# mLSTM phase: finer hand-off of the transposed head result between PE, ACT, DVE and Pool, with a later output-gate load and a split filler matmul unit

A Trainium2 kernel in raw Bass, reviewed for correctness before it was run.

## The reference

~~~python
import jax, jax.numpy as jnp
from jax import lax
import numpy as np
D_MODEL = 1024
BATCH = 1
SEQ = 1024
DEPTH = 1
N_MEM = 256
ML_HEADS = 4
ML_DIM = 1024
ML_HEAD_DIM = ML_DIM // ML_HEADS
ML_CHUNK = 128
HG_EXPAND = 128
HG_DIM = 1024
HG_HEADS = HG_DIM // HG_EXPAND
HG_VDIM = HG_DIM // HG_HEADS
HG_CHUNK = 64
X_HEADS = 4
X_HEAD_DIM = D_MODEL // X_HEADS
D_FF = 2816
CONV_W = 3
EPS = 1e-6
IN_SPLITS = (2 * ML_DIM, ML_DIM, ML_DIM, 4 * ML_HEADS,
             HG_DIM, HG_DIM, HG_DIM, HG_DIM, HG_DIM,
             D_MODEL, D_MODEL)
IN_DIM = 4 * ML_DIM + 4 * ML_HEADS + 5 * HG_DIM + 2 * D_MODEL
kernel_name = "hybrid_mlstm_hgrn2_gated_merge_encoder"
def rmsnorm(x, g):
    xf = x.astype(jnp.float32)
    y = xf * lax.rsqrt(jnp.mean(xf * xf, axis=-1, keepdims=True) + EPS)
    return (y * g.astype(jnp.float32)).astype(x.dtype)
def dwconv(x, w, b):
    c = x.shape[-1]
    k = w.shape[0]
    y = lax.conv_general_dilated(x, w[:, None, :].astype(x.dtype), window_strides=(1,),
                                 padding=[(k // 2, k // 2)],
                                 dimension_numbers=('NWC', 'WIO', 'NWC'),
                                 feature_group_count=c)
    return y + b.astype(x.dtype)
def to_heads(t, h):
    b, s, c = t.shape
    return t.reshape(b, s, h, c // h).transpose(0, 2, 1, 3)
def head_rmsnorm(t, g):
    b, h, s, d = t.shape
    t = t.transpose(0, 2, 1, 3)
    y = t * lax.rsqrt(jnp.mean(t * t, axis=-1, keepdims=True) + EPS)
    return y.reshape(b, s, h * d) * g.astype(jnp.float32)
def split_cols(t, sizes):
    out, o = [], 0
    for n in sizes:
        out.append(t[..., o:o + n])
        o += n
    return out
def to_chunks(t, l):
    nc = t.shape[2] // l
    return jnp.moveaxis(t.reshape(t.shape[:2] + (nc, l) + t.shape[3:]), 2, 0)
def from_chunks(t):
    t = jnp.moveaxis(t, 0, 2)
    return t.reshape(t.shape[:2] + (t.shape[2] * t.shape[3],) + t.shape[4:])
def mlstm_scan(q, k, v, log_i, log_f):
    b_, h_, s_, d = q.shape
    l = ML_CHUNK
    causal = jnp.tril(jnp.ones((l, l), dtype=bool))
    def step(carry, inp):
        c_st, n_st, m_st = carry
        qc, kc, vc, ic, fc = inp
        bcum = jnp.cumsum(fc, axis=-1)
        log_d = jnp.where(causal, bcum[..., :, None] - bcum[..., None, :] + ic[..., None, :], -jnp.inf)
        m_inter = bcum + m_st[..., None]
        m_t = jnp.maximum(m_inter, jnp.max(log_d, axis=-1))
        dmat = jnp.exp(log_d - m_t[..., None])
        sc = jnp.einsum('bhtd,bhsd->bhts', qc, kc) * dmat
        w_inter = jnp.exp(m_inter - m_t)
        num = jnp.einsum('bhts,bhsv->bhtv', sc, vc) + w_inter[..., None] * jnp.einsum('bhtk,bhkv->bhtv', qc, c_st)
        den = jnp.sum(sc, axis=-1) + w_inter * jnp.einsum('bhtk,bhk->bht', qc, n_st)
        hc = num / jnp.maximum(jnp.abs(den), jnp.exp(-m_t))[..., None]
        g_end = bcum[..., -1]
        log_w = g_end[..., None] - bcum + ic
        m_new = jnp.maximum(g_end + m_st, jnp.max(log_w, axis=-1))
        wgt = jnp.exp(log_w - m_new[..., None])
        decay = jnp.exp(g_end + m_st - m_new)
        c_new = decay[..., None, None] * c_st + jnp.einsum('bhs,bhsk,bhsv->bhkv', wgt, kc, vc)
        n_new = decay[..., None] * n_st + jnp.einsum('bhs,bhsk->bhk', wgt, kc)
        return (c_new, n_new, m_new), hc
    init = (jnp.zeros((b_, h_, d, d), jnp.float32), jnp.zeros((b_, h_, d), jnp.float32),
            jnp.zeros((b_, h_), jnp.float32))
    xs = (to_chunks(q, l), to_chunks(k, l), to_chunks(v, l), to_chunks(log_i, l), to_chunks(log_f, l))
    _, hs = lax.scan(step, init, xs)
    return from_chunks(hs)
def hgrn2_scan(q, k, v, log_f):
    b_, h_, s_, dk = q.shape
    dv = v.shape[-1]
    l = HG_CHUNK
    causal = jnp.tril(jnp.ones((l, l), dtype=bool))[:, :, None]
    def step(s_st, inp):
        qc, kc, vc, fc = inp
        bcum = jnp.cumsum(fc, axis=-2)
        rel = bcum[:, :, :, None, :] - bcum[:, :, None, :, :]
        dec = jnp.exp(jnp.where(causal, rel, -jnp.inf))
        att = jnp.einsum('bhtk,bhtsk,bhsk->bhts', qc, dec, kc)
        oc = jnp.einsum('bhts,bhsv->bhtv', att, vc) + jnp.einsum('bhtk,bhkv->bhtv', qc * jnp.exp(bcum), s_st)
        b_end = bcum[:, :, -1]
        kd = kc * jnp.exp(b_end[:, :, None] - bcum)
        s_new = jnp.exp(b_end)[..., None] * s_st + jnp.einsum('bhsk,bhsv->bhkv', kd, vc)
        return s_new, oc
    init = jnp.zeros((b_, h_, dk, dv), jnp.float32)
    xs = (to_chunks(q, l), to_chunks(k, l), to_chunks(v, l), to_chunks(log_f, l))
    _, os_ = lax.scan(step, init, xs)
    return from_chunks(os_)
def flip(t):
    return jnp.flip(t, axis=2)
def setup_inputs(seed: int = 0) -> dict:
    key = jax.random.key(seed)
    ks = jax.random.split(key, 26)
    f32 = jnp.float32
    def nrm(k, shape, scale):
        return jax.random.normal(k, shape, f32) * scale
    def gain(k, shape):
        return 1.0 + 0.02 * jax.random.normal(k, shape, f32)
    fbias_mask = jnp.array([0.0, 1.0, 0.0, 1.0], f32)[:, None]
    ml_gate_b = (fbias_mask * jnp.linspace(3.0, 6.0, ML_HEADS, dtype=f32)[None, :])[None] \
        + nrm(ks[6], (DEPTH, 4, ML_HEADS), 0.1)
    return {
        "x": nrm(ks[0], (BATCH, SEQ, D_MODEL), 1.0),
        "mem": nrm(ks[1], (BATCH, N_MEM, D_MODEL), 1.0),
        "norm_mix_g": gain(ks[2], (DEPTH, D_MODEL)),
        "w_in": nrm(ks[3], (DEPTH, D_MODEL, IN_DIM), D_MODEL ** -0.5),
        "ml_conv_w": nrm(ks[4], (DEPTH, CONV_W, 2 * ML_DIM), CONV_W ** -0.5),
        "ml_conv_b": nrm(ks[5], (DEPTH, 2 * ML_DIM), 0.02),
        "ml_gate_b": ml_gate_b,
        "ml_norm_g": gain(ks[7], (DEPTH, ML_DIM)),
        "hg_lb": nrm(ks[8], (2, DEPTH + 1, HG_DIM), 0.1),
        "hg_norm_g": gain(ks[9], (DEPTH, HG_DIM)),
        "w_branch_m": nrm(ks[10], (DEPTH, ML_DIM, D_MODEL), ML_DIM ** -0.5),
        "w_branch_h": nrm(ks[11], (DEPTH, HG_DIM, D_MODEL), HG_DIM ** -0.5),
        "w_out": nrm(ks[12], (DEPTH, D_MODEL, D_MODEL), D_MODEL ** -0.5),
        "norm_x_g": gain(ks[13], (DEPTH, D_MODEL)),
        "norm_mem_g": gain(ks[14], (DEPTH, D_MODEL)),
        "w_q_x": nrm(ks[15], (DEPTH, D_MODEL, D_MODEL), D_MODEL ** -0.5),
        "w_kv_x": nrm(ks[16], (DEPTH, D_MODEL, 2 * D_MODEL), D_MODEL ** -0.5),
        "w_o_x": nrm(ks[17], (DEPTH, D_MODEL, D_MODEL), D_MODEL ** -0.5),
        "norm_ffn_g": gain(ks[18], (DEPTH, D_MODEL)),
        "w_up": nrm(ks[19], (DEPTH, D_MODEL, 2 * D_FF), D_MODEL ** -0.5),
        "ffn_conv_w": nrm(ks[20], (DEPTH, CONV_W, D_FF), CONV_W ** -0.5),
        "ffn_conv_b": nrm(ks[21], (DEPTH, D_FF), 0.02),
        "w_down": nrm(ks[22], (DEPTH, D_FF, D_MODEL), D_FF ** -0.5),
        "norm_final_g": gain(ks[23], (D_MODEL,)),
    }
def reference(x, mem, norm_mix_g, w_in, ml_conv_w, ml_conv_b, ml_gate_b, ml_norm_g, hg_lb,
              hg_norm_g, w_branch_m, w_branch_h, w_out, norm_x_g, norm_mem_g, w_q_x, w_kv_x,
              w_o_x, norm_ffn_g, w_up, ffn_conv_w, ffn_conv_b, w_down, norm_final_g):
    f32 = jnp.float32
    dt = x.dtype
    bsz, seq, _ = x.shape
    lb_all = jnp.cumsum(jax.nn.softmax(hg_lb.astype(f32), axis=1), axis=1)
    for l in range(DEPTH):
        z = rmsnorm(x, norm_mix_g[l])
        proj = z @ w_in[l]
        (ml_qk, ml_v, ml_o, ml_g, hg_q, hg_ff, hg_fb, hg_i, hg_g,
         gate_m, gate_h) = split_cols(proj, IN_SPLITS)
        qk = jax.nn.silu(dwconv(ml_qk, ml_conv_w[l], ml_conv_b[l]))
        q_m = to_heads(qk[..., :ML_DIM], ML_HEADS).astype(f32)
        k_m = to_heads(qk[..., ML_DIM:], ML_HEADS).astype(f32) * (ML_HEAD_DIM ** -0.5)
        v_m = to_heads(ml_v, ML_HEADS).astype(f32)
        gates = (ml_g.reshape(bsz, seq, 4, ML_HEADS) + ml_gate_b[l].astype(dt)).astype(f32)
        gates = gates.transpose(2, 0, 3, 1)
        h_fwd = mlstm_scan(q_m, k_m, v_m, gates[0], jax.nn.log_sigmoid(gates[1]))
        h_bwd = flip(mlstm_scan(flip(q_m), flip(k_m), flip(v_m), flip(gates[2]),
                                flip(jax.nn.log_sigmoid(gates[3]))))
        y_m = (head_rmsnorm(h_fwd + h_bwd, ml_norm_g[l]) * jax.nn.sigmoid(ml_o.astype(f32))).astype(dt)
        lb = lb_all[:, l].reshape(2, HG_HEADS, 1, HG_EXPAND)
        q_h = to_heads(jax.nn.silu(hg_q), HG_HEADS).astype(f32)
        v_h = to_heads(hg_i, HG_HEADS).astype(f32)
        f_fwd = lb[0] + (1.0 - lb[0]) * jax.nn.sigmoid(to_heads(hg_ff, HG_HEADS).astype(f32))
        f_bwd = lb[1] + (1.0 - lb[1]) * jax.nn.sigmoid(to_heads(hg_fb, HG_HEADS).astype(f32))
        o_fwd = hgrn2_scan(q_h, 1.0 - f_fwd, v_h, jnp.log(f_fwd))
        o_bwd = flip(hgrn2_scan(flip(q_h), flip(1.0 - f_bwd), flip(v_h), flip(jnp.log(f_bwd))))
        y_h = (head_rmsnorm(o_fwd + o_bwd, hg_norm_g[l]) * jax.nn.silu(hg_g.astype(f32))).astype(dt)
        merged = jax.nn.sigmoid(gate_m) * (y_m @ w_branch_m[l]) + jax.nn.sigmoid(gate_h) * (y_h @ w_branch_h[l])
        x = x + merged @ w_out[l]
        u = rmsnorm(x, norm_x_g[l])
        mn = rmsnorm(mem, norm_mem_g[l])
        q_x = (u @ w_q_x[l]).reshape(bsz, seq, X_HEADS, X_HEAD_DIM)
        kv = (mn @ w_kv_x[l]).reshape(bsz, N_MEM, 2, X_HEADS, X_HEAD_DIM)
        scores = jnp.einsum('bshd,bmhd->bhsm', q_x.astype(f32), kv[:, :, 0].astype(f32)) * (X_HEAD_DIM ** -0.5)
        probs = jax.nn.softmax(scores, axis=-1).astype(dt)
        att = jnp.einsum('bhsm,bmhd->bshd', probs, kv[:, :, 1]).reshape(bsz, seq, D_MODEL)
        x = x + att @ w_o_x[l]
        u = rmsnorm(x, norm_ffn_g[l])
        up = u @ w_up[l]
        a = dwconv(up[..., :D_FF], ffn_conv_w[l], ffn_conv_b[l])
        x = x + (jax.nn.gelu(a) * up[..., D_FF:]) @ w_down[l]
    return rmsnorm(x, norm_final_g)
_drawn_inputs = setup_inputs
def setup_inputs(seed=0):
    import zlib
    import numpy as np
    out = dict(_drawn_inputs(seed))
    spreads = {}
    factors = {'norm_mix_g': 3.933,
     'ml_conv_b': 64.0,
     'ml_norm_g': 21.671,
     'hg_lb': 8.0,
     'hg_norm_g': 8.0,
     'norm_x_g': 8.0,
     'norm_mem_g': 8.0,
     'norm_ffn_g': 14.424,
     'ffn_conv_b': 19.316,
     'norm_final_g': 8.441}
    for name, (base, spread) in spreads.items():
        noise = np.random.default_rng([zlib.crc32(name.encode()), seed]).standard_normal(out[name].shape)
        drawn = base * np.exp(spread * noise) if base else spread * noise
        out[name] = __import__('jax').numpy.asarray(drawn.astype(out[name].dtype))
    for name, factor in factors.items():
        out[name] = (out[name] * factor).astype(out[name].dtype)
    return out
~~~

## The kernel before

This version passed the check below.

Parts that the change does not touch are left out, as marked.

~~~python
from contextlib import ExitStack
import concourse.bass as bass
from concourse import mybir
ALU = mybir.AluOpType
ACT = mybir.ActivationFunctionType
F32 = mybir.dt.float32
F32R = mybir.dt.float32r
U8 = mybir.dt.uint8
AX_X = mybir.AxisListType.X
P = 128
D = 1024
T = 1024
M = 256
KT = D // P
NT = T // P
HALF = T // 2
BC = 256
FF = 2816
EPS = 1e-6
ML_HEADS, HG_HEADS, X_HEADS = 4, 8, 4
XN = 6
LEVELS = 7
ROWS = 36
BWD = 32
GATE_COL = 4096
HG_T_COL, HG_N_COL, MERGE_COL = 4112, 7184, 9232
# ... lines 27 to 40 left out
KV = 8
FIRST_UNITS = KV + 2
B_HGT = KV + 1
B_HGN = B_HGT + 12
B_ML = B_HGN + 8
B_GATE = B_ML + 16
B_BRANCH = B_GATE + 8
B_OUT = B_BRANCH + 8
B_Q = B_OUT + 4
B_O = B_Q + 4
B_FF = B_O + 4
NFF = FF // BC
FF_TURNS = (NFF - 3) // 2
# ... lines 54 to 68 left out
class Line:
    def __init__(self, eng, sem):
        self.eng, self.sem, self.n = eng, sem, 0
    def __call__(self, ins):
        self.n += 1
        ins.then_inc(self.sem, 1)
        self.eng.wait_ge(self.sem, self.n)
    def free(self, ins):
        self.n += 1
        ins.then_inc(self.sem, 1)
# ... lines 79 to 99 left out
def build(nc, A, out):
# ... lines 101 to 104 left out
    with ExitStack() as ctx:
        def sb(name, shape, dt=F32, c=ctx):
            return c.enter_context(nc.sbuf_tensor(name, shape, dt))
        def sem(name):
            return ctx.enter_context(nc.semaphore(name))
        def dram(name, shape):
            return nc.dram_tensor(name, shape, F32, kind="Internal").ap()
# ... lines 112 to 179 left out
        with ExitStack() as c:
# ... lines 181 to 183 left out
            Y = sb("Y", [P, 2, T], F32, c)
            tot = sb("tot", [P, 2 * (T - NT)], F32, c)
            X = sb("X", [P, 2, T], F32, c)
# ... lines 187 to 193 left out
        with ExitStack() as c:
# ... lines 195 to 206 left out
            C = sb("C", [P, 2, 2, BC + 1], F32, c)
# ... lines 208 to 218 left out
        with ExitStack() as c:
            acc = sb("acc", [P, NT, D], F32, c)
            with ExitStack() as c1:
                kx = sb("kx", [P, 8, M], F32, c1)
                vx = sb("vx", [P, 2, D], F32, c1)
                with ExitStack() as c2:
                    PT = sb("PT", [P, 2, T], F32, c2)
# ... lines 226 to 237 left out
        ps = ctx.enter_context(nc.psum_tensor("ps", [P, 8, 512], F32))
# ... lines 239 to 262 left out
        m_w_ld = [sem("m_w_ld%d" % k) for k in range(2)]
        m_og, m_y, m_yt, m_ytc, m_st, op_hi, op_lo, gt_ld0 = [
            sem(n) for n in ("m_og", "m_y", "m_yt", "m_ytc", "m_st", "op_hi", "op_lo", "gt_ld0")]
        gt_ld1, gt_sig, br_done, br_st0, br_st1, kx_ld, a_sc, a_mx = [
            sem(n) for n in ("gt_ld1", "gt_sig", "br_done", "br_st0", "br_st1", "kx_ld", "a_sc", "a_mx")]
# ... lines 268 to 362 left out
        def _(pool):
# ... lines 364 to 464 left out
                    pool.wait_ge(h_yt, HG_HEADS)
                    for k in range(2):
                        load_rows(wrow, 1, 0, k, m_w_ld[k])
            load_q(0)
            pool.wait_ge(st[0], 16 * 21)
            pool.wait_ge(st[1], 16 * 20)
            load_v(0)
            hg_pool(0, False)
            with pool.Fori(1, HG_HEADS - 1) as h:
                hg_pool(h, False)
            hg_pool(HG_HEADS - 1, True)
            pool.wait_ge(conv_st, 256)
            pool.wait_ge(h_y, HG_HEADS)
            pool.wait_ge(h_st, 128)
            pool.wait_ge(st[0], 16 * 29)
            pool.wait_ge(st[1], 16 * 28)
            def ml_pool(j, first, last=False):
                line.restart()
                pool.wait_ge(m_kn, j + 1)
                pool.wait_ge(m_sel, j + 1)
                for s in range(NT):
                    jump = NT - 1 - 2 * s
                    if s:
                        if s == 1:
                            pool.wait_ge(m_q_ld, j * 16 + 16)
                        if s in (1, NT // 2):
                            pool.wait_ge(m_w_ld[s // 4], j * 32 + 32)
                        if s >= 3:
                            pool.wait_ge(m_in, j * NT + s - 1)
                        pool.tensor_tensor(view(qw, s % 2 * 4 * P, [2 * P, 2], [P, 2], [1, P]),
                                           view(mq, s * P, [jump * P, 2], [T, 2], [1, P]),
                                           view(wrow, s * P, [T + jump * P, 2], [0, 2], [1, P]), ALU.mult).then_inc(m_qw, 1)
                    if s < NT - 1:
                        if s >= 2:
                            pool.wait_ge(m_ub, j * (NT - 1) + s - 1)
                        pool.tensor_tensor(kw[:, s % 2], view(kN, s * BC, [jump * BC, 2], [1, BC]),
                                           view(hcol, 2 * NT + 2 * s, [2 * jump + 1, 2], [0, BC]), ALU.mult).then_inc(m_kw, 1)
                    if s == 0:
                        if not first:
                            pool.wait_ge(m_st, j * 16)
                        pool.dma_start(mo[:], mN[:, ml_cols(j, 1)].rearrange("(c p) n -> p c n", p=P)).then_inc(m_o_ld, 16)
                        if not last:
                            pool.wait_ge(m_sc, j + 1)
                            load_mk(j + 1)
                        else:
                            pool.wait_ge(m_sc, ML_HEADS)
                            pool.wait_ge(h_st, 128)
                            pool.dma_start(mk[:], yT_d[D:D + BC, :].rearrange("(k p) t -> p k t", p=P)).then_inc(y_ld, 16)
                    if s == NT // 2 and not last:
                        pool.wait_ge(m_in, j * NT + NT // 2)
                        load_rows(Em, 0, j + 1, 0, m_e_ld[0])
                        pool.wait_ge(m_qw, j * (NT - 1) + NT // 2 - 1)
                        load_rows(wrow, 1, j + 1, 0, m_w_ld[0])
                if not last:
                    pool.wait_ge(m_qw, j * (NT - 1) + NT - 1)
                    load_mq(j + 1)
                    load_rows(wrow, 1, j + 1, 1, m_w_ld[1])
                    pool.wait_ge(m_in, j * NT + NT)
                    load_rows(Em, 0, j + 1, 1, m_e_ld[1])
                    load_mv(j + 1)
                pool.wait_ge(m_ss, j + 1)
                line(pool.tensor_tensor(rstd[:, 1], ss[:, 1], per_ml[:].to_broadcast([P, 8]), ALU.mult))
                line(pool.tensor_tensor(rstd[:, 1], rstd[:, 1], eps_col[:].to_broadcast([P, 8]), ALU.add))
                signal(pool, pool.tensor_tensor(rstd[:, 1], rstd[:, 1], negh[:].to_broadcast([P, 8]), ALU.pow), m_rs, j + 1)
            ml_pool(0, True)
            with pool.Fori(1, ML_HEADS - 1) as j:
                ml_pool(j, False)
            ml_pool(ML_HEADS - 1, False, True)
            def operand_loads(dst, src, tiles, loaded):
                for k in tiles:
                    pool.dma_start(dst[:, k], src[k * P:(k + 1) * P, :]).then_inc(loaded[k], 16)
            def gate_loads(q):
                j, kind, c = q // 4, 1 - q // 2 % 2, q % 2
                r = kind * D + j * BC + c * P
                pool.dma_start(gt[:, q % 2], mgT[r:r + P, :]).then_inc(gt_ld[q % 2], 16)
# ... lines 540 to 580 left out
        def _(act):
# ... lines 582 to 626 left out
            for w in range(2, len(NORM0)):
# ... lines 628 to 635 left out
                if w == 2:
                    act.wait_ge(col_tr, 1)
                    line.free(act.activation(colT[:, 0:112], ps[:, 3, 0:112], ACT.Copy))
                    signal(act, act.activation(colT[:, 112:200], ps[:, 3, P:P + 88], ACT.Copy), col_ready, 1)
            split_hi(Blk(KV + 1))
# ... lines 641 to 678 left out
            for b in range(2):
                ins = act.activation(qc[:, 12 * b:12 * b + 12],
                                     view(ps, (4 + b) * 512, [ROWS, 12], [BWD, 2], [1, 4]), ACT.Copy)
                line.free(ins)
            line(act.activation(decb[:].rearrange("p c d h -> p (c d h)"), ps[:, 6, 0:64], ACT.Copy))
            act.sem_inc(grow_act, 2)
# ... lines 685 to 790 left out
            def ml_act(j, step, last=False):
# ... lines 792 to 805 left out
                def squares(s):
                    act.wait_ge(m_hm, j * NT + s + 1)
                    for d, c in ((0, s), (1, NT - 1 - s)):
# ... lines 809 to 811 left out
                        elif d:
                            line(ins)
                        else:
                            line.free(ins)
                for s in range(NT - 1):
                    if s == 1:
                        split_hi(b[1])
                    if s == 5:
                        split_hi(b[1].ahead(1))
                    if s > NT // 2:
                        squares(s - 1)
                    if s < 6:
                        gate_unit(s)
                    if s == 3:
                        act.wait_ge(m_o_ld, j * 16 + 16)
                        signal(act, act.activation(mo[:], mo[:], ACT.Sigmoid), m_og, j + 1)
                    if s == NT // 2 and not last:
                        decay_exp(j + 1, 0)
                if last:
                    act.wait_ge(y_ld, 16)
                    act.wait_ge(m_kw, ML_HEADS * (NT - 1))
                    signal(act, act.activation(y_hi[:], mk[:], ACT.Copy), y_cut, 1)
                squares(NT - 2)
                squares(NT - 1)
                gate_unit(6)
                if not last:
                    token_keys(j + 1)
                    decay_exp(j + 1, 1)
                else:
                    gate_unit(7)
                    for p in range(2):
                        operand_hi(p, a_hi, a_raw, p + 2)
                act.wait_ge(m_yt, j + 1)
                staged = mo[:].rearrange("p c n -> p (c n)").rearrange("p (k t) -> p k t", k=2)
                for k in range(2):
                    o = (4 + 2 * k if last else 2 + 4 * k) * 512
                    ins = act.activation(staged[:, k], psw[:, o:o + D], ACT.Copy, scale=gcol[:, k:k + 1])
                    if k:
                        signal(act, ins, m_ytc, j + 1)
                    else:
                        line.free(ins)
                act.dma_start(yT_d[at(rowy, BC), :].rearrange("(k p) t -> p k t", p=P), staged).then_inc(m_st, 16)
                if not last:
                    gate_unit(7)
            token_keys(0)
            ml_act(0, 0)
            with act.Fori(1, ML_HEADS - 1) as j:
                ml_act(j, 2)
            ml_act(ML_HEADS - 1, 2, True)
            for p in range(2, KT):
                operand_hi(p, a_hi, a_raw, (p + 2) % KT)
            q = 0
            for n in range(8):
                split_hi(Blk(B_BRANCH + n + 1))
                if n == 0:
                    for k in range(KT):
                        operand_hi(KT + k, b_hi, b_raw)
                        if k == 1:
                            for u in range(4):
                                if u % 2 == 0:
                                    act.wait_ge(st[u // 2], 16 * (37 - u // 2))
                                unit_out(Blk(B_BRANCH), u)
                if n == 7:
                    for k in range(KT - 2):
                        operand_hi(2 * KT + k, a_hi, a_raw)
                for c in range(2):
                    act.wait_ge(gt_ld[q % 2], 16 * (q // 2 + 1))
                    signal(act, act.activation(gt[:, q % 2], gt[:, q % 2], ACT.Sigmoid), gt_sig, q + 1)
                    if n:
                        act.wait_ge(br_done, q - 1)
                        unit_out(Blk(B_BRANCH + n), 2 * c)
                        unit_out(Blk(B_BRANCH + n), 2 * c + 1)
                    if n % 2:
                        act.wait_ge(br_done, q + 1)
                    if n == 7:
                        signal(act, act.activation(a_hi[:, KT - 2 + c], mg[:, c], ACT.Copy), op_hi, 3 * KT - 1 + c)
                    elif n % 2:
                        r = (n // 2) * BC + c * P
# ... lines 890 to 993 left out
        def _(dve):
# ... lines 995 to 1035 left out
            for k in range(4):
                split_lo(Blk(B_HGT + k + 1))
                if k == 0:
                    dve.wait_ge(grow_ld, 64)
                    for d in range(2):
                        r = slice(BWD * d, BWD * d + 4)
                        line.free(dve.tensor_scalar(gi[r], gi[r], gate_bias[r, 0:1], None, ALU.add))
                        line(dve.tensor_scalar(gf[r], gf[r], gate_bias[r, 1:2], None, ALU.add))
                    signal(dve, dve.scalar_tensor_tensor(gw[:, 0], gf[:], -1.0, gf[:], ALU.mult, ALU.min), grow_dve, 1)
                if k == 1:
                    dve.wait_ge(grow_act, 1)
                    line(dve.scalar_tensor_tensor(gf[:], gf[:], 0.0, gw[:, 1], ALU.min, ALU.subtract))
                    F_, B_ = slice(0, 4), slice(BWD, BWD + 4)
                    line.free(dve.tensor_tensor_scan(gm[F_], gf[F_], gi[F_], 0.0, ALU.add, ALU.max))
                    line.free(dve.tensor_tensor_scan(gm[B_, ::-1], gf[B_, ::-1], gi[B_, ::-1], 0.0, ALU.add, ALU.max))
                    line.free(dve.tensor_tensor_scan(gbc[F_], greset[F_], gf[F_], 0.0, ALU.mult, ALU.add))
                    line(dve.tensor_tensor_scan(gbc[B_, ::-1], greset[B_, ::-1], gf[B_, ::-1], 0.0, ALU.mult, ALU.add))
                    line(dve.tensor_tensor(gi[:], gi[:], gbc[:], ALU.subtract))
                    line(dve.tensor_tensor(gbc[:], gbc[:], gm[:], ALU.subtract))
                    line.free(dve.tensor_copy(gms[F_, 1:NT], gm[F_, P - 1:T - P:P]))
                    line.free(dve.tensor_copy(gms[B_, 0:NT - 1], gm[B_, P::P]))
                    line.free(dve.tensor_copy(gre[F_], gbc[F_, P - 1::P]))
                    line(dve.tensor_copy(gre[B_], gbc[B_, 0::P]))
                    c3 = lambda a: a.rearrange("p (c t) -> p c t", c=NT)
                    bc = lambda a: a[:].rearrange("p (c o) -> p c o", o=1).to_broadcast([ROWS, NT, P])
                    line.free(dve.tensor_tensor(c3(gw[:, 0]), c3(gbc[:]), bc(gms), ALU.add))
                    line.free(dve.tensor_tensor(c3(gw[:, 2]), c3(gi[:]), bc(gre), ALU.add))
                    line.free(dve.tensor_scalar(gw[:, 1], gm[:], -1.0, None, ALU.mult))
                    signal(dve, dve.tensor_tensor(gdec[:], gre[:], gms[:], ALU.add), grow_dve, 2)
                if k == 2:
# ... lines 1066 to 1082 left out
            def hg_start(h):
                line.free(dve.tensor_copy(lb_h[:, 0], lb[:, :, at(h, 1)].rearrange("p d o -> p (d o)")))
                line(dve.tensor_copy(lb_h[:, 1], lb_rest[:, :, at(h, 1)].rearrange("p d o -> p (d o)")))
                dve.wait_ge(h_sgate, h + 1)
# ... lines 1087 to 1099 left out
            def head_cols(j):
                line.free(dve.tensor_copy(hcol[:], cols[:, 0:2, :, :, at(j, 1)].rearrange("p q c d o -> p q c (d o)")))
                signal(dve, dve.tensor_copy(hdec[:], decb[:, :, :, at(j, 1)].rearrange("p c d o -> p c (d o)")), m_sel, j + 1)
            def input_cols(j):
# ... lines 1104 to 1110 left out
            def hg_dve(h, step, last=False):
# ... lines 1112 to 1117 left out
                if step:
                    dve.wait_ge(h_ytc, h)
                line.free(dve.tensor_copy(gcol[:, 0:1], hg_g[:, at(h, 1)]))
                f2 = dve.snap(h * 2) if step else 0
                line.free(dve.tensor_copy(cw[:, :, 0:3].rearrange("p c w -> p w c"), mcw[:, :, at(f2, 2)]))
                line(dve.tensor_copy(cw[:, :, 3:4].rearrange("p c w -> p (c w)"), mcb[:, at(f2, 2)]))
                split_lo(bN)
# ... lines 1125 to 1160 left out
                U = lambda d, c: psw[:, 2048 + d * D + c * P:2048 + d * D + (c + 1) * P]
# ... lines 1162 to 1165 left out
                for k in range(1, NT - 1):
                    line.free(dve.scalar_tensor_tensor(Sall[:, 0, k + 1], Sall[:, 0, k], tot[:, o + NT + k:o + NT + k + 1], U(0, k), ALU.mult, ALU.add))
                    c = NT - 1 - k
                    ins = dve.scalar_tensor_tensor(Sall[:, 1, c - 1], Sall[:, 1, c], tot[:, o + c:o + c + 1], U(1, c), ALU.mult, ALU.add)
# ... lines 1170 to 1184 left out
                for c in range(NT):
                    ins = dve.scalar_tensor_tensor(qs[:, c * P:(c + 1) * P], psw[:, 2048 + c * P:2048 + (c + 1) * P], rstd[:, 1, c:c + 1],
                                                   gv[:, c], ALU.mult, ALU.mult)
                    if c < NT - 1:
                        line.free(ins)
                    else:
                        signal(dve, ins, h_y, h + 1)
# ... lines 1192 to 1207 left out
            def ml_dve(j, step, last=False):
                line.restart()
                b = [Blk(B_GATE, j, step), Blk(B_GATE + 1, j, step)]
                for h in range(2):
                    decayed_scores(j, h)
                if not step:
                    dve.wait_ge(h_st, 128)
                for s in range(NT):
                    g = j * NT + s
                    cf, cb = s, NT - 1 - s
                    step_c = 2 * (cb - cf) + 1
                    dve.wait_ge(m_in, g + 1)
                    raw_den = view(ps, 2 * 512 + BC, [512, 2])
                    line(dve.tensor_tensor(den[:, 0], raw_den, view(hcol, 2 * cf, [step_c, 2]), ALU.max))
                    line(dve.scalar_tensor_tensor(den[:, 0], raw_den, -1.0, den[:, 0], ALU.mult, ALU.max))
                    line(dve.reciprocal(den[:, 1], den[:, 0]))
                    for d, c in ((0, cf), (1, cb)):
                        if s < NT // 2:
                            ins = dve.tensor_scalar(Hm[:, c], ps[:, 2 + d, 0:BC], den[:, 1, d:d + 1], None, ALU.mult)
                        else:
                            ins = dve.scalar_tensor_tensor(Hm[:, c], ps[:, 2 + d, 0:BC], den[:, 1, d:d + 1], Hm[:, c], ALU.mult, ALU.add)
                        if d:
                            signal(dve, ins, m_hm, g + 1)
                        else:
                            line.free(ins)
                    if s < NT - 1:
                        for d, c, done in ((0, cf, m_uf), (1, cb, m_ub)):
                            dve.wait_ge(done, j * (NT - 1) + s + 1)
                            u = ps[:, 4 + 2 * d:6 + 2 * d, 0:BC + 1]
                            if s:
                                ins = dve.scalar_tensor_tensor(C[:, d], C[:, d], hdec[:, c, d:d + 1], u, ALU.mult, ALU.add)
                            else:
                                ins = dve.tensor_copy(C[:, d], u)
                            if d:
                                signal(dve, ins, m_c, j * (NT - 1) + s + 1)
                            else:
                                line.free(ins)
                    if s == 1:
                        split_lo(b[1])
                        if step:
                            dve.wait_ge(m_ytc, j)
                        f2 = dve.snap(j * 2) if step else 0
                        line(dve.tensor_copy(gcol[:], ml_g[:, at(f2, 2)]))
                    if s == NT // 2 and not last:
                        input_cols(j + 1)
                        decay_args(j + 1, 0)
                    if s == 5:
                        split_lo(b[1].ahead(1))
                if not last:
                    head_cols(j + 1)
                    decay_args(j + 1, 1)
                else:
                    dve.wait_ge(y_cut, 1)
                    signal(dve, dve.tensor_tensor(y_lo[:], mk[:], y_hi[:], ALU.subtract), y_sub, 1)
                dve.wait_ge(m_og, j + 1)
                dve.wait_ge(m_rs, j + 1)
                for c in range(NT):
                    ins = dve.scalar_tensor_tensor(Hm[:, c], Hm[:, c], rstd[:, 1, c:c + 1], mo[:, c], ALU.mult, ALU.mult)
                    if c < NT - 1:
                        line.free(ins)
                    else:
                        signal(dve, ins, m_y, j + 1)
            ml_dve(0, 0)
            with dve.Fori(1, ML_HEADS - 1) as j:
                ml_dve(j, 2)
            ml_dve(ML_HEADS - 1, 2, True)
            def operand_lo(o, hi, lo, loaded, k=None):
                k = o % KT if k is None else k
                dve.wait_ge(op_hi, o + 1)
                signal(dve, dve.tensor_tensor(lo[:, k], loaded[:, k], hi[:, k], ALU.subtract), op_lo, o + 1)
            for p in range(KT):
                operand_lo(p, a_hi, a_lo, a_raw, (p + 2) % KT)
            q = 0
            for n in range(8):
                split_lo(Blk(B_BRANCH + n + 1))
                if n == 0:
                    for k in range(KT):
                        operand_lo(KT + k, b_hi, b_lo, b_raw)
# ... lines 1286 to 1355 left out
            natural_add(B_O, 16)
            def down_adds(g, before, ks=range(16)):
                for k in ks:
                    dve.wait_ge(f_dn, g.times(16, k + 1 - 16 * before))
                    a = acc[:, k // 2, (k % 2) * HALF:(k % 2 + 1) * HALF]
                    signal(dve, dve.tensor_tensor(a, a, ps[:, 4 + k % 4], ALU.add), f_acc, g.times(16, k + 1 - 16 * before))
            def ff_dve(g, last=False):
                f = g.times(2)
                f = f if isinstance(f, int) else dve.snap(f)
                line.free(dve.tensor_copy(cw[:, :, 0:3].rearrange("p c w -> p w c"), fcw[:, :, at(f, 2)]))
                line(dve.tensor_copy(cw[:, :, 3:4].rearrange("p c w -> p (c w)"), fcb[:, at(f, 2)]))
                split_lo(g.up(1))
# ... lines 1368 to 1408 left out
        def _(pe):
# ... lines 1410 to 1414 left out
            W = (whi, wlo)
            def half_T(b, u, part, op, done=1):
                c, t = u // 2, u % 2
                if part == 0:
                    wait_bank(b, u)
                    if u == 0:
                        pe.wait_ge(w_lo, b.count())
                ks = range(4 * part, 4 * part + 4)
                for k in ks:
                    for q, (sw, mw) in enumerate(((0, 0), (0, 1), (1, 0))):
                        ins = pe.matmul(ps[:, u], W[sw][:, b.slot, k, c * P:(c + 1) * P], op[mw][:, k, t * HALF:(t + 1) * HALF],
                                        start=k == 0 and q == 0, stop=k == KT - 1 and q == 2)
                if part and done:
                    ins.then_inc(unit_done, done)
            def first_T(b, op, o0):
                pe.wait_ge(w_lo, b.count())
                for k in range(KT):
                    pe.wait_ge(op_lo, o0 + k + 1)
                    for u in range(4):
# ... lines 1434 to 1439 left out
                        if k == KT - 1:
                            ins.then_inc(unit_done, 1)
            def half_N(b, u, part, op, o0=None, ks=range(KT)):
                t = 2 * u + part
                if part == 0 and ks[0] == 0:
                    wait_bank(b, u)
                    if u == 0:
                        pe.wait_ge(w_lo, b.count())
                for k in ks:
                    if o0 is not None and u == part == 0:
                        pe.wait_ge(op_lo, o0 + k + 1)
                    for q, (sw, mw) in enumerate(((0, 0), (0, 1), (1, 0))):
                        ins = pe.matmul(ps[:, u, part * BC:(part + 1) * BC], op[sw][:, k, t * P:(t + 1) * P], W[mw][:, b.slot, k],
                                        start=k == 0 and q == 0, stop=k == KT - 1 and q == 2)
                if part and ks[-1] == KT - 1:
                    ins.then_inc(unit_done, 1)
            def whole(fn, b, op):
# ... lines 1457 to 1522 left out
            def hg_pe(h, step):
                bT, bN = Blk(B_ML, h, step), Blk(B_ML + 1, h, step)
                chunk = lambda t, c: t[:, c * P:(c + 1) * P]
                pair = lambda k, c: psw[:, 2048 + k * D + c * P:2048 + k * D + (c + 1) * P]
                fill = iter([(half_T, bT, u, p) for u in range(4) for p in range(2)] + [(half_N, bN, u, p) for u in range(4) for p in range(2)])
                def dense(n=1):
                    for _ in range(n):
                        f, b, u, p = next(fill)
                        f(b, u, p, opA)
                pe.wait_ge(h_ksum, h + 1)
# ... lines 1533 to 1537 left out
                ins.then_inc(h_lv, 1)
                dense()
                for l in range(LEVELS):
                    hh = 1 << l
# ... lines 1542 to 1552 left out
                    ins.then_inc(h_lv, 1)
                    dense()
                pe.wait_ge(h_updy, h * LEVELS + LEVELS)
                pe.wait_ge(h_upd, h * LEVELS + LEVELS)
                for d in range(2):
# ... lines 1558 to 1560 left out
                    ins.then_inc(h_kdt, 1)
                    dense()
                pe.wait_ge(h_vld, h * 32 + 32)
                for d in range(2):
# ... lines 1565 to 1567 left out
                    ins.then_inc(h_u, 1)
                dense(2)
                pe.wait_ge(h_s, h + 1)
                for c in range(NT):
# ... lines 1572 to 1576 left out
                    for k, (l_, r_) in enumerate(parts):
                        ins = pe.matmul(pair(0, c), l_, r_, start=k == 0, stop=k == len(parts) - 1)
                ins.then_inc(h_o, 1)
                dense(3)
                pe.wait_ge(h_y, h + 1)
                for c in range(NT):
                    ins = pe.transpose(pair(1, c), chunk(qs, c), ident[:])
                ins.then_inc(h_yt, 1)
                dense()
            hg_pe(0, 0)
            with pe.Fori(1, HG_HEADS) as h:
                hg_pe(h, 2)
            def ml_scores(j):
                pe.wait_ge(m_q_ld, j * 16 + 16)
                pe.wait_ge(m_kn, j + 1)
                for c in range(NT):
                    o = 2048 + c * P
                    for k in range(2):
                        ins = pe.matmul(psw[:, o:o + P], mk[:, k, c * P:(c + 1) * P], mq[:, k, c * P:(c + 1) * P], start=k == 0, stop=k == 1)
                ins.then_inc(m_sc, 1)
            def ml_keys(j):
                pe.wait_ge(m_k_ld, j * 16 + 16)
                for c in range(NT):
                    for k in range(2):
                        o = 2048 + c * BC + k * P
                        ins = pe.transpose(psw[:, o:o + P], mk[:, k, c * P:(c + 1) * P], ident[:])
                ins.then_inc(m_kt, 1)
            def result_T(j, banks):
                pe.wait_ge(m_y, j + 1)
                for k in range(2):
                    for c in range(NT):
                        o = banks[k] * 512 + c * P
                        ins = pe.transpose(psw[:, o:o + P], Hm[:, c, k * P:(k + 1) * P], ident[:])
                ins.then_inc(m_yt, 1)
            def ml_pe(j, step, last=False):
                b = [Blk(B_GATE, j, step), Blk(B_GATE + 1, j, step)]
                fill = iter([(b[k], u, p) for k in range(2) for u in range(4) for p in range(2)])
                def dense():
                    b_, u, part = next(fill)
                    c, t = u // 2, u % 2
                    if part == 0:
                        pe.wait_ge(ev_done, b_.unit(u - 2))
                        if u == 0:
                            pe.wait_ge(w_lo, b_.count())
                    for k in range(4 * part, 4 * part + 4):
                        for q, (sw, mw) in enumerate(((0, 0), (0, 1), (1, 0))):
                            ins = pe.matmul(ps[:, u % 2], W[sw][:, b_.slot, k, c * P:(c + 1) * P], opA[mw][:, k, t * HALF:(t + 1) * HALF],
                                            start=k == 0 and q == 0, stop=k == KT - 1 and q == 2)
                    if part:
                        ins.then_inc(unit_done, 1)
                if not step:
                    ml_keys(0)
                    dense()
                    ml_scores(0)
                    dense()
                    pe.wait_ge(ev_done, b[0].unit(-1))
                    pe.wait_ge(m_one, 1)
                pe.wait_ge(m_v_ld, j * 16 + 16)
                for s in range(NT):
                    g, u7 = j * NT + s, j * (NT - 1) + s
                    if s:
                        pe.wait_ge(m_qw, u7)
                        pe.wait_ge(m_c, u7)
                        pe.wait_ge(m_hm, g)
                        for d in range(2):
                            for k in range(2):
                                pe.matmul(ps[:, 2 + d, 0:BC + 1], qw[:, s % 2, d, k], C[:, d, k], start=k == 0, stop=False)
                    elif step:
                        pe.wait_ge(m_ytc, j)
                    if s in (0, NT // 2):
                        pe.wait_ge(m_p, j * 2 + s // 4 + 1)
                    for d, c in ((0, s), (1, NT - 1 - s)):
                        ins = pe.matmul(ps[:, 2 + d, 0:BC + 1], Em[:, d, c * P:(c + 1) * P], mv[:, c], start=s == 0, stop=True)
                    ins.then_inc(m_in, 1)
                    if s >= (1 if step else 3):
                        dense()
                    if s < NT - 1:
                        pe.wait_ge(m_kw, u7 + 1)
                        if s == 0:
                            pe.wait_ge(m_p, j * 2 + 2)
                        for d, c, done in ((0, s, m_uf), (1, NT - 1 - s, m_ub)):
                            for k in range(2):
                                ins = pe.matmul(ps[:, 4 + 2 * d + k, 0:BC + 1], kw[:, s % 2, d, k * P:(k + 1) * P], mv[:, c], start=True, stop=True)
                            ins.then_inc(done, 1)
                        dense()
                if not last:
                    ml_keys(j + 1)
                    dense()
                    ml_scores(j + 1)
                    result_T(j, (2, 6))
                dense()
                if last:
                    dense()
            pe.wait_ge(h_ytc, HG_HEADS)
            pe.wait_ge(h_y, HG_HEADS)
            ml_pe(0, 0)
            with pe.Fori(1, ML_HEADS - 1) as j:
                ml_pe(j, 2)
            ml_pe(ML_HEADS - 1, 2, True)
            def branch_first(b):
                pe.wait_ge(w_lo, b.count())
                pe.wait_ge(y_sub, 1)
                pe.wait_ge(m_hm, ML_HEADS * NT)
                for k in range(KT):
                    op = (y_hi, y_lo) if k < 2 else opA
                    if k == 2:
                        result_T(ML_HEADS - 1, (4, 6))
                    if k >= 2:
                        pe.wait_ge(op_lo, k - 1)
                    for u in (2, 3, 0, 1) if k == 0 else range(4):
                        if k == u == 0:
                            pe.wait_ge(ev_done, b.unit(-1))
                        c, t = u // 2, u % 2
                        for q, (sw, mw) in enumerate(((0, 0), (0, 1), (1, 0))):
                            ins = pe.matmul(ps[:, u], W[sw][:, b.slot, k, c * P:(c + 1) * P], op[mw][:, k, t * HALF:(t + 1) * HALF],
                                            start=k == 0 and q == 0, stop=k == KT - 1 and q == 2)
                        if k == KT - 1:
                            ins.then_inc(unit_done, 1)
                    if k == 1:
                        ins.then_inc(y_rd, 1)
            branch_first(Blk(B_BRANCH))
            first_T(Blk(B_BRANCH + 1), opB, KT)
            for n in range(2, 8):
                whole(half_T, Blk(B_BRANCH + n), opB if n % 2 else opA)
            def natural(b0, o0, w0):
                for part, ks in ((0, range(KT - 2)), (0, range(KT - 2, KT)), (1, range(KT))):
                    for u in range(4):
                        half_N(Blk(b0), u, part, opA, o0, ks)
                for n in range(1, 4):
                    for u in range(4):
                        for part in range(2):
                            half_N(Blk(b0 + n), u, part, opA)
                            if n == 3 and (u, part) >= (1, 1):
                                norm_tr(w0 + 2 * u + part - 3, na)
            natural(B_OUT, 2 * KT, 10)
            for j in range(X_HEADS):
                b = Blk(B_Q + j)
                if j == 0:
                    pe.wait_ge(n_lo, 14)
                    pe.wait_ge(w_lo, b.count())
                    for u in (0, 2, 1, 3):
                        if u == 1:
                            pe.wait_ge(n_lo, 18)
                        for part in range(2):
                            half_T(b, u, part, opA, (1, 2, 0, 1)[u])
                            if u == 0 or (u, part) == (2, 0):
                                norm_tr(15 + part + u, na)
                    pe.wait_ge(kx_ld, 32)
                fill = iter([(Blk(B_Q + j + 1), u, p) for u in range(4) for p in range(2)] if j + 1 < X_HEADS else [])
                def dense():
                    for f in fill:
                        half_T(*f, opA)
                        break
# ... lines 1730 to 1750 left out
                for t in range(NT):
                    r = NT * j + t
                    if t < NT - 1:
                        dense()
                    pe.wait_ge(a_nrm, r + 1)
                    if t >= 2:
# ... lines 1757 to 1772 left out
                ins.then_inc(a_att, 1)
                dense()
            natural(B_O, 3 * KT, 18)
            wd = [w_[:, :, :, :].rearrange("p s k n -> p s (k n)").rearrange("p s (k n) -> p s k n", k=2) for w_ in W]
            HH = (h_hi, h_lo)
# ... lines 1778 to 1821 left out
_INS = ["x", "mem", "norm_mix_g", "w_in", "ml_conv_w", "ml_conv_b", "ml_gate_b", "ml_norm_g", "hg_lb", "hg_norm_g",
# ... lines 1823 to 1841 left out
def kernel(**inputs):
# ... lines 1843 to 1848 left out
    aps = {n: nc.dram_tensor(f"in_{n}", a.shape, mybir.dt.from_np(a.dtype), kind="ExternalInput").ap()
           for n, a in arrays.items()}
    out = nc.dram_tensor("out_x", (1, T, D), F32, kind="ExternalOutput").ap()
# ... lines 1852 to 1855 left out
~~~

## The change

The change shortens the turn from one mLSTM head to the next. ACT announces each half of the transposed result as it leaves PSUM, so `m_ytc` counts two per head and PE can start the next head once the first half is out. Pool prepares the step-1 operands before it waits to refill `mo` and `mk`. The last filler unit is cut in two around `result_T`, so PE has dense work while it waits for `m_y`.

~~~diff
--- before.py
+++ after.py
@@ -498,9 +498,9 @@
                         if s >= 2:
                             pool.wait_ge(m_ub, j * (NT - 1) + s - 1)
                         pool.tensor_tensor(kw[:, s % 2], view(kN, s * BC, [jump * BC, 2], [1, BC]),
                                            view(hcol, 2 * NT + 2 * s, [2 * jump + 1, 2], [0, BC]), ALU.mult).then_inc(m_kw, 1)
-                    if s == 0:
+                    if s == 1:
                         if not first:
                             pool.wait_ge(m_st, j * 16)
                         pool.dma_start(mo[:], mN[:, ml_cols(j, 1)].rearrange("(c p) n -> p c n", p=P)).then_inc(m_o_ld, 16)
                         if not last:
@@ -845,12 +845,9 @@
                 staged = mo[:].rearrange("p c n -> p (c n)").rearrange("p (k t) -> p k t", k=2)
                 for k in range(2):
                     o = (4 + 2 * k if last else 2 + 4 * k) * 512
                     ins = act.activation(staged[:, k], psw[:, o:o + D], ACT.Copy, scale=gcol[:, k:k + 1])
-                    if k:
-                        signal(act, ins, m_ytc, j + 1)
-                    else:
-                        line.free(ins)
+                    signal(act, ins, m_ytc, j * 2 + 1 + k)
                 act.dma_start(yT_d[at(rowy, BC), :].rearrange("(k p) t -> p k t", p=P), staged).then_inc(m_st, 16)
                 if not last:
                     gate_unit(7)
             token_keys(0)
@@ -1244,9 +1241,9 @@
                                 line.free(ins)
                     if s == 1:
                         split_lo(b[1])
                         if step:
-                            dve.wait_ge(m_ytc, j)
+                            dve.wait_ge(m_ytc, j * 2)
                         f2 = dve.snap(j * 2) if step else 0
                         line(dve.tensor_copy(gcol[:], ml_g[:, at(f2, 2)]))
                     if s == NT // 2 and not last:
                         input_cols(j + 1)
@@ -1610,21 +1607,23 @@
                 ins.then_inc(m_yt, 1)
             def ml_pe(j, step, last=False):
                 b = [Blk(B_GATE, j, step), Blk(B_GATE + 1, j, step)]
                 fill = iter([(b[k], u, p) for k in range(2) for u in range(4) for p in range(2)])
-                def dense():
-                    b_, u, part = next(fill)
+                def piece(b_, u, part, ks):
                     c, t = u // 2, u % 2
-                    if part == 0:
+                    if ks[0] == 0:
                         pe.wait_ge(ev_done, b_.unit(u - 2))
                         if u == 0:
                             pe.wait_ge(w_lo, b_.count())
-                    for k in range(4 * part, 4 * part + 4):
+                    for k in ks:
                         for q, (sw, mw) in enumerate(((0, 0), (0, 1), (1, 0))):
                             ins = pe.matmul(ps[:, u % 2], W[sw][:, b_.slot, k, c * P:(c + 1) * P], opA[mw][:, k, t * HALF:(t + 1) * HALF],
                                             start=k == 0 and q == 0, stop=k == KT - 1 and q == 2)
-                    if part:
+                    if ks[-1] == KT - 1:
                         ins.then_inc(unit_done, 1)
+                def dense():
+                    b_, u, part = next(fill)
+                    piece(b_, u, part, range(4 * part, 4 * part + 4))
                 if not step:
                     ml_keys(0)
                     dense()
                     ml_scores(0)
@@ -1641,9 +1640,9 @@
                         for d in range(2):
                             for k in range(2):
                                 pe.matmul(ps[:, 2 + d, 0:BC + 1], qw[:, s % 2, d, k], C[:, d, k], start=k == 0, stop=False)
                     elif step:
-                        pe.wait_ge(m_ytc, j)
+                        pe.wait_ge(m_ytc, j * 2 - 1)
                     if s in (0, NT // 2):
                         pe.wait_ge(m_p, j * 2 + s // 4 + 1)
                     for d, c in ((0, s), (1, NT - 1 - s)):
                         ins = pe.matmul(ps[:, 2 + d, 0:BC + 1], Em[:, d, c * P:(c + 1) * P], mv[:, c], start=s == 0, stop=True)
@@ -1662,11 +1661,14 @@
                 if not last:
                     ml_keys(j + 1)
                     dense()
                     ml_scores(j + 1)
+                    rest = next(fill)
+                    piece(*rest, range(KT // 2, 3 * KT // 4))
                     result_T(j, (2, 6))
-                dense()
-                if last:
+                    piece(*rest, range(3 * KT // 4, KT))
+                else:
+                    dense()
                     dense()
             pe.wait_ge(h_ytc, HG_HEADS)
             pe.wait_ge(h_y, HG_HEADS)
             ml_pe(0, 0)
~~~

## The check

The check is the build for the chip, then a run in the instruction-level simulator with its race detector on. The run must end, and the outputs must be finite and agree with the reference within bounds. The ways it can end:

A. it passes
B. a data race: two accesses to the same memory (SBUF, PSUM or DRAM) that nothing orders, a PSUM bank conflict among them
C. a semaphore race: a wait that different increments can meet, or an increment or clear that is not ordered with a wait and can change what the wait sees
D. deadlock or hang: instructions wait on each other for ever, whether the build finds the cycle, the simulator stops, or the run times out
E. NaN or inf turns up in an output or on the way
F. wrong values: finite, but they differ from the reference by more than the check allows
G. a read of memory that was never written or still holds another tile's data, or an access out of bounds
H. the build refuses the kernel: no space, an operand or instruction that the hardware rules do not allow, or a check of the builder such as low-precision accumulation
I. the chip stops the program with an error

## The review, before the run

**PSUM banks 2, 3, 6 and 7 across the head boundary (highest risk).** `result_T(j, (2, 6))` puts half k=0 in banks 2–3 and half k=1 in banks 6–7. ACT reads them with `o = (4 + 2 * k if last else 2 + 4 * k) * 512`, 1024 columns each. It now signals `m_ytc` as `j * 2 + 1 + k`. After head j-1, the value 2j-1 means banks 2–3 have been read, and 2j means banks 6–7 have been read too.

PE in head j waits `pe.wait_ge(m_ytc, j * 2 - 1)`. That is enough for the `Em`×`mv` matmuls into `ps[:, 2 + d, ...]`. In the same step s=0, however, PE also runs the state updates into `ps[:, 4 + 2 * d + k, 0:BC + 1]`. For d=1 these are banks 6 and 7 with `start=True`. ACT's k=1 copy of head j-1 must be finished by then.

The waits PE passes between `result_T(j-1)` and that write, taking j=1:
- `m_v_ld` ≥ 32: load issued by Pool at the end of its head 0, independent of the copies.
- `m_ytc` ≥ 1: only the first copy.
- `m_p` ≥ 3 and ≥ 4: DVE's `decayed_scores(1, h)`. Its visible inputs are the scores and `decay_exp`, and ACT runs `decay_exp(j + 1, 1)` before it waits on `m_yt`.
- `m_kw` ≥ 8: Pool's `kw` at s=0, behind `m_kn` ≥ 2 and `m_sel` ≥ 2. ACT's `token_keys(j + 1)` precedes the `m_yt` wait, and DVE's `head_cols` precedes `m_y`.

None of these follows the second copy. The filler gives no order either: for `step` heads the first `dense()` of the head comes after the s=0 updates. DVE waits for `m_ytc` ≥ 2j only at s=1. Pool's `m_st` wait comes after `kw` of s=0, and now after `kw` of s=1.

The old `wait_ge(m_ytc, j)` covered both halves. The new one leaves ACT's read of banks 6–7 and PE's write unordered for j = 1, 2, 3. ACT's second copy is a 1024-column activation, about 1 µs, while only four 257-column matmuls precede the d=1 write. An actual collision depends on timing, but the missing edge does not. The PSUM page of the Trainium skill describes a TensorE write against a ScalarE read in one bank and quadrant as a collision that software must prevent.

**`m_ytc` counts.** There are two increments per head on one engine. DVE's `j * 2` correctly covers both reads of `gcol` before it is overwritten. A wait for `m_ytc` in the omitted code with the old scale would become too weak; none is visible.

**Split filler unit.** Before the tail, 14 pieces are consumed in every head (2+5+7 for j=0, 7+7 for later ones). A `dense()` takes the 15th, and `rest` is (b[1], 3, 1). `range(4, 6)` neither waits nor increments; `range(6, 8)` ends at k=7 and increments `unit_done` once. The open accumulation is in bank 1, which `result_T` does not touch. Safe.

**Progress.** `m_y` needs `m_rs` and `m_og`, and neither needs unit 7. In a head that is not the last, `gate_unit(7)` runs after the copies. No cycle found.

**`mo` and `mk` loads moved to s=1.** `mo` is still guarded by `m_st` ≥ 16j, and ACT waits `m_o_ld` at its s=3. `mk` is still guarded by `m_sc` ≥ j+1, and `load_mq(j + 1)` still follows that wait. Safe.

**`qw`/`kw` slot 1 written earlier.** The last `qw` reader is covered by `m_in` ≥ jNT+NT at the end of the previous head. The last `kw` reader is covered through `m_sel`, after DVE has waited on `m_ub`. For j=0, `m_kn` and `m_sel`, together with Pool's own `h_st` wait before `ml_pool(0, True)`, order the slots after the earlier phase. Safe.

**`staged` DMA.** Both copies are now signalled before the DMA is issued. Safe.

**Numerics and shapes.** The order of accumulation and the operands are unchanged.

Least trusted place: the s=0, d=1 update into banks 6–7 behind `pe.wait_ge(m_ytc, j * 2 - 1)`.

A 13%, B 78%, C 3%, D 2%, E 0.5%, F 2%, G 0.5%, H 0.5%, I 0.5%.

Forecast: B

## The result

The version failed with a data race.

~~~text
PsumBankConflict: PSUM bank conflict (core 0): PE WRITE(ps) and the earlier Activation READ(ps) both use PSUM bank 6, partitions 0-31, and nothing orders them: the earlier instruction is Activation instruction #469 and engine PE is only synchronized with Activation instructions through #468. Two engines may not access one 2048-byte PSUM bank within the same 32-partition quadrant at the same time, reads included and whether or not their bytes overlap (here partitions 0-127 on Activation and 0-127 on PE): the bank is one single-ported RAM per partition and the hardware does not arbitrate. On trn2 the NEFF runs to completion and NRT reports TRAINIUM_NC_ERROR_TYPE_PSUM_COLLISION (NRT_EXEC_COMPLETED_WITH_ERR, code 1004), a colliding read can return corrupted data and a colliding Activation or DVE write is mostly dropped; measured for every pairing of a PE write, an Activation read or write and a DVE read or write in one block, clean across quadrants and across banks. Order the two with a semaphore wait, or put them on different banks. (neuron-cc's scheduler fences such pairs, in a pass concourse does not run; Tile serializes the accesses to each PSUM bank.)
Prior Instruction I-2017 : ACT Activation wait:S[m_ytc]>=1 out=[dt.float32@mo_set+1024:[[2048, 128], [1, 1024]]] in=[dt.float32@ps_set+3072:[[4096, 128], [1, 1024]], 0, dt.float32@gcol_set+1:[[2, 128], [1, 1]], 0] func=ActivationFunctionType.Copy  update:S[m_ytc]++1
Current Instruction I-9148 :  PE Matmult out=[dt.float32@ps_set+3072:[[4096, 128], [1, 257]]] in=[dt.float32@mv_set+1799:[[2056, 128], [1, 257]], dt.float32@kw_set+256:[[1024, 128], [1, 128]]] start_tensor_calc=True stop_tensor_calc=True tile_size=(128, 128) tile_position=(0, 0) 
~~~

## The repair

A later version passed the same check. Against the failing version:

~~~diff
--- before.py
+++ after.py
@@ -1647,18 +1647,20 @@
                     for d, c in ((0, s), (1, NT - 1 - s)):
                         ins = pe.matmul(ps[:, 2 + d, 0:BC + 1], Em[:, d, c * P:(c + 1) * P], mv[:, c], start=s == 0, stop=True)
                     ins.then_inc(m_in, 1)
                     if s >= (1 if step else 3):
                         dense()
                     if s < NT - 1:
                         pe.wait_ge(m_kw, u7 + 1)
                         if s == 0:
                             pe.wait_ge(m_p, j * 2 + 2)
+                            if step:
+                                pe.wait_ge(m_ytc, j * 2)
                         for d, c, done in ((0, s, m_uf), (1, NT - 1 - s, m_ub)):
                             for k in range(2):
                                 ins = pe.matmul(ps[:, 4 + 2 * d + k, 0:BC + 1], kw[:, s % 2, d, k * P:(k + 1) * P], mv[:, c], start=True, stop=True)
                             ins.then_inc(done, 1)
                         dense()
                 if not last:
                     ml_keys(j + 1)
                     dense()
                     ml_scores(j + 1)
~~~

## Why

**The fault.** ACT empties the transposed head result in two copies, with `o = (4 + 2 * k if last else 2 + 4 * k) * 512`. For a head that is not the last, k=0 reads columns 1024–2047 of `psw` (banks 2 and 3) and k=1 reads 3072–4095 (banks 6 and 7). Before the change, only k=1 raised `m_ytc`, so the PE wait `pe.wait_ge(m_ytc, j)` covered both copies. The change raises it after each copy, `signal(act, ins, m_ytc, j * 2 + 1 + k)`, and weakens the PE wait to `pe.wait_ge(m_ytc, j * 2 - 1)`. That value is reached after k=0 alone.

It is enough for the `Em` matmuls, which write banks 2 and 3. In the same step, though, PE goes on to `ps[:, 4 + 2 * d + k, 0:BC + 1]`, and d=1 writes banks 6 and 7. No wait in between follows the second copy. ACT runs `token_keys(j + 1)` and `decay_exp(j + 1, 1)` before it waits on `m_yt`. The `m_kw` increment for s=0 comes before Pool's `m_st` wait.

**The message, decoded.**
- The ACT instruction reads `ps_set+3072` with scale `gcol_set+1`, which is k=1. It carries `wait:S[m_ytc]>=1`, the value that head 0's first copy signals.
- The PE instruction writes `ps_set+3072` with 257 columns, which is bank 6. Its `mv_set+1799` is 7 × 257, so c = 7, and `kw_set+256` is slot 0, d=1, k=0. That is s=0 with `NT - 1 - s` = 7.
- PE is synchronised through #468, and the unordered read is #469. This fits j=1, where `j * 2 - 1` = 1 admits PE after the first of head 0's two copies.

By the code the same edge is missing for j=2 and j=3. The printed report names one pair and does not show those.

**The repair.** At s=0, `if step: pe.wait_ge(m_ytc, j * 2)` stands just before the update matmuls. For j = 1, 2, 3 it asks for 2, 4, 6, which is both copies of the previous head. It is a real ordering edge on the copies themselves, so it cures the fault and does not merely silence the check. Head 0 has no earlier copy and needs no wait. The early wait `j * 2 - 1` stays, so PE can still start on banks 2 and 3 after the first copy. The new wait also holds back the d=0 updates in banks 4 and 5, which the conflict did not require.

The wait closes no cycle that shows. In ACT's program the second copy comes after the wait for `m_yt` and after its own first copy, PE issued that `m_yt` at the end of the previous head, and the repaired version ran to its end.

The repaired version keeps the move to `if s == 1:` in Pool, the split through `piece` and DVE's `j * 2`. It passes with them, so none of these caused the failure.

**Not settled.** The report states a missing order. It does not show whether the two accesses overlapped in simulated time, or whether any output would have been wrong.

## On a chip

Yes, it can do harm on a chip. The PSUM page of the Trainium skill says that a TensorE write meeting a ScalarE read in one bank and quadrant is not arbitrated, ends with status 1004 and mostly gives the reader wrong data. The matmul also overwrites columns 3072–3328, which the copy may still have to read, so by the code a write that lands before that read spoils the result even without a collision; whether the timing would bring the two together on a chip is not shown.

## The review in hindsight

The review was right and named the exact pair: the s=0, d=1 update into banks 6 and 7 against ACT's second copy. The deciding step was to list every bank that PE writes after `pe.wait_ge(m_ytc, j * 2 - 1)`, instead of only the matmuls directly behind that wait. It then took each remaining wait on the way (`m_v_ld`, `m_p`, `m_kw`) and asked whether its producer runs after the second copy. The program order on ACT, with `token_keys` and `decay_exp` ahead of the `m_yt` wait, and on Pool and DVE answered that question as far as the printed code shows, and the place of the first `dense()` ruled out the filler as an accidental edge. The tool's offsets match the predicted instruction pair. The review found the other parts of the change safe, and the passing repaired version, which keeps them, agrees. No real flaw shows.

## What to carry to other kernels

When one completion signal is split into finer ones and a wait is lowered to the first of them, list every PSUM bank that the waiting engine touches from there until its next wait on the later signal. A wait that covered two buffers may have protected writes many lines further down. For each such write, check that some wait follows the later read itself, since a wait that is met by work issued before that read does not order the write after it. TensorE and ScalarE need an ordering edge per bank and quadrant, as the PSUM page of the Trainium skill states.
